# A change to a kernel

A Trainium2 kernel in Tile. Each change is traced through the code before it is run; then its result is given, and at the end why.

## The inputs

From the reference program:

~~~python
D_MODEL = 1024
BATCH = 1
SEQ = 256
DEPTH = 2
GRID_W = 64
CTX_LEN = 256
ROPE_BASE = 10000.0
N_MOD = 6
MLA_HEADS = 8
MLA_Q_RANK = 256
MLA_KV_RANK = 128
MLA_NOPE = 64
MLA_ROPE = 32
MLA_V = 64
MLA_SCALE = (MLA_NOPE + MLA_ROPE) ** -0.5
Q_BLOCK = 128
RET_HEADS = 8
RET_DK = 64
RET_DV = 64
RET_CHUNK = 128
DN_HEADS = 8
DN_DK = 128
DN_DV = 128
DN_CONV = 5
DN_CHUNK = 64
PEER_HEADS = 8
PEER_KEYS = 128
PEER_N = PEER_KEYS * PEER_KEYS
PEER_QDIM = 256
PEER_TOPK = 16
PEER_BLOCK = 128
DEEPNORM_ALPHA = (2 * DEPTH) ** 0.25
DEEPNORM_BETA = (8 * DEPTH) ** -0.25
N_EVEN = (DEPTH + 1) // 2
N_ODD = DEPTH // 2
AR_SIZES = (MLA_Q_RANK, MLA_KV_RANK, MLA_ROPE, RET_HEADS * RET_DK, RET_HEADS * RET_DK, RET_HEADS * RET_DV, RET_HEADS * RET_DV)
AR_IN = MLA_Q_RANK + MLA_KV_RANK + MLA_ROPE + 2 * RET_HEADS * RET_DK + 2 * RET_HEADS * RET_DV
AR_OUT = MLA_HEADS * MLA_V + RET_HEADS * RET_DV
DN_IN = 2 * DN_HEADS * DN_DK + 2 * DN_HEADS * DN_DV + 4 * DN_HEADS
~~~

The reference program's inputs, by name, type and shape:

~~~text
x: float32 [1, 256, 1024]
c: float32 [1, 1024]
ctx: float32 [1, 256, 1024]
c_ctx: float32 [1024]
ada_w: float32 [2, 1024, 6144]
ada_b: float32 [2, 6144]
ln1_g: float32 [2, 1024]
ln1_b: float32 [2, 1024]
ln2_g: float32 [2, 1024]
ln2_b: float32 [2, 1024]
ar_w_in: float32 [1, 1024, 2464]
mla_q_norm: float32 [1, 256]
mla_w_uq: float32 [1, 256, 768]
mla_kv_norm: float32 [1, 128]
mla_w_ukv: float32 [1, 128, 1024]
ret_gn_g: float32 [1, 512]
ar_w_out: float32 [1, 1024, 1024]
dn_w_in: float32 [1, 1024, 4128]
dn_conv: float32 [1, 5, 3072]
dn_a_log: float32 [1, 2, 8]
dn_dt_bias: float32 [1, 2, 8]
dn_norm_g: float32 [1, 128]
dn_w_out: float32 [1, 1024, 1024]
peer_w_q: float32 [2, 1024, 2048]
peer_k1: float32 [2, 8, 128, 128]
peer_k2: float32 [2, 8, 128, 128]
peer_u: float32 [2, 16384, 1024]
peer_v: float32 [2, 16384, 1024]
~~~

## The kernel

This version passes the check below. Parts that the changes do not touch are left out, as marked.

~~~python
import math
from contextlib import ExitStack
from itertools import chain, count, cycle
import numpy as np
import concourse.bass as bass
import concourse.tile as tile
from concourse import mybir
F32 = mybir.dt.float32
F32R = mybir.dt.float32r
F16 = mybir.dt.float16
I32 = mybir.dt.int32
U32 = mybir.dt.uint32
# ... lines 13 to 17 left out
P = 128
D = 1024
KD = D // P
T = 256
NTB = T // P
T2 = 2 * T
# ... lines 24 to 26 left out
NE = 128
# ... lines 28 to 31 left out
EARLY = 12, 24
# ... lines 33 to 35 left out
KLEAD = 14
STEPS = 0, 1, 1
ORDER = '30 32 20 22 24 26 34 00 02 36 04 06'
# ... lines 39 to 50 left out
def _consts():
# ... lines 52 to 100 left out
    c["own"] = (q[:, None] == np.arange(4)[None, :]).astype(np.float32)
# ... lines 102 to 104 left out
SMALL = {"ident": [P], "gt": [P], "le": [P], "lt": [P], "ge": [P], "own": [4], "par": [2], "nxt": [2, 4], "half": [2],
# ... lines 106 to 117 left out
def layout(i):
# ... lines 119 to 163 left out
    a["small"] = np.concatenate([a.pop(n).reshape(P, -1) for n in SMALL], 1)
    return a
def weave(*gens, until=None, steps=1):
    live = list(gens)
    while live:
        for g in list(live):
            if next(g, live) is live:
                live.remove(g)
        for _ in range(steps if until is not None else 0):
            next(until, None)
def pipe(gens, width, every=1):
    gens, live = list(gens), []
    for n in count():
        if not gens and not live:
            return
        if gens and len(live) < width and n % every == 0:
            live.append(gens.pop(0))
        for g in live[::-1]:
            if next(g, live) is live:
                live.remove(g)
            yield
# ... lines 185 to 187 left out
    def tile(self, *args, **kw):
        return next(self.pools).tile(*args, **kw)
# ... lines 190 to 193 left out
class Tags:
    def __init__(self, pool, **other):
        self.pool, self.other = pool, other
    def tile(self, shape, dtype, tag=None, **kw):
        pool, tag, bufs = self.other.get(tag, (self.pool, tag, kw.pop("bufs", None)))
        return pool.tile(shape, dtype, tag=tag, **{**kw, "bufs": bufs})
class Model:
# ... lines 201 to 204 left out
    def pool(self, es, name, bufs=1, space=None, side="left"):
        kw = {} if space is None else {"space": space}
        return es.enter_context(self.tc.tile_pool(name=name, bufs=bufs, side=side, reuse_waits="tile", **kw))
    def mm(self, out, l, r, start=True, stop=True):
        self.nc.tensor.matmul(out, l, r, start=start, stop=stop)
    def mm3(self, out, ls, rs, start, stop):
        m = self.mm
        m(out, ls[0], rs[0], start, False)
        m(out, ls[0], rs[1], False, False)
        m(out, ls[1], rs[0], False, stop)
    def split(self, pool, x, shape, tag, bufs=None, eng=None, hi_eng="act"):
# ... lines 216 to 230 left out
        self.c, at = {}, 0
# ... lines 232 to 252 left out
    def ada_first(self, pool, ps, xT):
# ... lines 254 to 257 left out
        for m in range(2):
            rows = pool.tile([2, D], F32, tag="adar", name=f"adar{m}", bufs=1)
            for h in range(2):
                g = 2 * m + h
                o = ps.tile([P, 512], F32, tag="ps", name=f"adap{g}")
                for k0 in range(0, KD, 4):
                    w = pool.tile([P, 4, 512], F32, tag="adaw", name=f"adaw{g}{k0}", bufs=3)
                    nc.sync.dma_start(w, self.a["ada_w"][g, :, k0:k0 + 4, :])
                    for k in range(4):
                        self.mm(o[:2, :], cc[:, k0 + k, :], w[:, k, :], k0 + k == 0, k0 + k == KD - 1)
                nc.scalar.copy(rows[:, h * 512:(h + 1) * 512], o[:2, :])
                nc.scalar.dma_start(xT[:, 2 * g:2 * g + 2, :], self.a["xT"][:, 2 * g:2 * g + 2, :])
            o = ps.tile([P, KD, 2], F32, tag="ps", name=f"adat{m}")
            for k in range(KD):
                self.mm(o[:, k, :], rows[:, k * P:(k + 1) * P], self.c["ident"][:2, :2])
# ... lines 273 to 294 left out
            o = ps.tile([P, 512], F32, tag="ps", name=f"adag{l}{m}{s}{h}")
# ... lines 296 to 299 left out
    def row_bcast(self, pool, out, col):
# ... lines 301 to 303 left out
        self.mm(out, g, self.c["ident"])
# ... lines 305 to 319 left out
    def norm_rows(self, pool, l, which, tag=None):
        rows = []
        for z in "gb":
            t = pool.tile([P, D], F32, name=f"l{z}{l}{which}", **({"tag": tag, "bufs": 2} if tag else {}))
            self.nc.gpsimd.dma_start(t, self.a[f"ln{which}_{z}"][l])
            rows.append(t)
        return rows
    def gates(self, pool, ps, l, which, streams):
        return {s: self.gate_row(pool, ps, l, 2 if which == 1 else 5, s) for s in streams}
    def norm(self, pool, x, ys, gate, z=None):
# ... lines 330 to 334 left out
        for h in range(2):
            sl = slice(h * 512, (h + 1) * 512)
            nc.vector.tensor_mul(t[:, sl], ys[h], gate[:, sl])
            if z is None:
# ... lines 339 to 344 left out
        rs = pool.tile([P, 2], F32, tag="lnrs", name=f"lnrs{n}", bufs=2)
        self.rstd(rs[:, :1], mv[:, 1:2], 1.0, "e5")
        nc.vector.scalar_tensor_tensor(rs[:, 1:], mv[:, 0:1], -1.0, rs[:, :1], ALU.mult, ALU.mult)
        nc.scalar.activation(x, t, AF.Identity, bias=rs[:, 1:], scale=rs[:, :1])
    def affine(self, eng, x, rows):
        eng.tensor_mul(x, x, rows[0])
        eng.tensor_add(x, x, rows[1])
    def modulate(self, pool, ps, l, m, x, s, hs, i0, ln):
        nc = self.nc
        sl = slice(i0 * P, (i0 + 2) * P)
# ... lines 355 to 362 left out
            o = ps.tile([P, 512], F32, tag="ps", name=f"xt{self.n}")
# ... lines 364 to 369 left out
    def norm_modulate(self, pool, ps, ln, mod, x, streams, ys, gates, hs, zs=None):
# ... lines 371 to 383 left out
    def mixer0(self, open_x, open_h):
        nc, a, c = self.nc, self.a, self.c
        es, eq, eh, ew, ep = (ExitStack() for _ in range(5))
        ps = self.pool(es, "m0ps", 8, PSUM, side="right")
        pcat = self.pool(es, "m0cat", 1, side="right")
        cat = [[pcat.tile([P, 4, T2], F32R, name=f"cat{n}{z}") for z in "hl"] for n in "ab"]
        def put(j, rows, x):
            hi, lo = cat[j // 4]
            nc.scalar.copy(hi[rows, j % 4, :], x)
            nc.vector.tensor_sub(lo[rows, j % 4, :], x, hi[rows, j % 4, :].bitcast(F32))
        pq = self.pool(eq, "m0q", 1)
        VM = pq.tile([P, 4, 512], F32, name="VM")
        rq = pq.tile([P, 4, T2], F32, name="rq")
        rk = pq.tile([P, 4, T2], F32, name="rk")
        rv = pq.tile([P, 4, 512], F32, name="rv")
        rg = pq.tile([P, 4, T2], F32, name="rg")
        kr = pq.tile([P, T2], F32, name="kr")
        ropeq = pq.tile([P, T2], F32, name="ropeq")
        cs = [pq.tile([P, 3, T2], F32R, name="cq" + z) for z in "hl"]
        ph = self.pool(eh, "m0h", 1)
        hh = ph.tile([P, KD, T2], F32R, name="h0h")
        hl = ph.tile([P, KD, T2], F32R, name="h0l")
# ... lines 406 to 412 left out
        with ExitStack() as e2:
            p = self.pool(e2, "m0ada", 1, side="right")
            xT = p.tile([P, KD, T2], F32, name="xT0")
            self.ada_first(p, ps, xT)
            ws = [weights(a["ar_in"][j], [P, KD, P], f"arw{j}") for j in range(3)]
            zs = [ps.tile([P, T2], F32, tag="ps", name=f"z{j}") for j in range(3)]
            for k in range(KD):
                for s in range(2):
                    sl = slice(s * T, (s + 1) * T)
# ... lines 422 to 429 left out
        ropek = p1.tile([P, T2], F32, name="ropek")
# ... lines 431 to 434 left out
        cq = p1.tile([P, 3, T2], F32, name="cq")
        def proj(j):
            ws = weights(a["ar_in"][j], [P, KD, P], f"arw{j}")
            o = ps.tile([P, T2], F32, tag="ps", name=f"z{j}")
# ... lines 439 to 441 left out
        def low():
            sqs = []
            for j in range(3):
                nc.scalar.copy(cq[:, j, :], zs[j])
                sq = p1.tile([P, T2], F32, tag="sq", name=f"sq{j}", bufs=3)
                nc.scalar.activation(sq, cq[:, j, :], AF.Square)
                sqs.append(sq)
            yield
            ss = ps.tile([P, 8], F32, tag="ps", name="cqss")
            for tb in range(4):
                sl = slice(tb * P, (tb + 1) * P)
                self.mm(ss[:, tb:tb + 1], sqs[0][:, sl], c["ones"][:, :1], True, False)
                self.mm(ss[:, tb:tb + 1], sqs[1][:, sl], c["ones"][:, :1], False, True)
                self.mm(ss[:, 4 + tb:5 + tb], sqs[2][:, sl], c["ones"][:, :1])
            v = p1.tile([P, 8], F32, name="cqv")
            nc.vector.tensor_scalar(v[:, :4], ss[:, :4], 1.0 / 256, 1e-6, ALU.mult, ALU.add)
            nc.vector.tensor_scalar(v[:, 4:], ss[:, 4:], 1.0 / 128, 1e-6, ALU.mult, ALU.add)
            r = p1.tile([P, 8], F32, name="cqr")
            nc.scalar.activation(r, v, AF.Sqrt)
            nc.vector.reciprocal(r, r)
            nc.vector.tensor_mul(v, v, r)
            nc.vector.tensor_mul(v, v, r)
            nc.vector.tensor_scalar(v, v, -0.5, 1.5, ALU.mult, ALU.add)
            nc.vector.tensor_mul(r, r, v)
            yield
            for b in range(2):
                o = ps.tile([P, T2], F32, tag="ps", name=f"cqb{b}")
                for tb in range(4):
                    self.row_bcast(p1, o[:, tb * P:(tb + 1) * P], r[:, b * 4 + tb:b * 4 + tb + 1])
                for i in ((0, 1), (2,))[b]:
                    g = qn[:, i:i + 1] if i < 2 else kvn
                    nc.vector.scalar_tensor_tensor(cq[:, i, :], cq[:, i, :], g, o, ALU.mult, ALU.mult)
                    nc.scalar.copy(cs[0][:, i, :], cq[:, i, :])
                    nc.vector.tensor_sub(cs[1][:, i, :], cq[:, i, :], cs[0][:, i, :].bitcast(F32))
            yield
            w = pw.tile([P, 512], F32, tag="w", name="uv", bufs=2)
            nc.sync.dma_start(w, a["uv"])
            ws = self.split(pw, w, [P, 512], "arw")
            yield
            for tb in range(4):
                o = ps.tile([P, 512], F32, tag="ps", name=f"vm{tb}")
                sl = slice(tb * P, (tb + 1) * P)
                self.mm3(o, (cs[0][:, 2, sl], cs[1][:, 2, sl]), ws, True, True)
                nc.scalar.copy(VM[:, tb, :], o)
        def key():
            o = proj(3)
            t1 = p1.tile([P, T2], F32, tag="sq", name="krt", bufs=3)
            nc.vector.tensor_mul(t1, o, ropek)
            t2 = p1.tile([P, T2], F32, tag="sq", name="krs", bufs=3)
            nc.scalar.copy(t2[64:P, :], t1[0:64, :])
            nc.vector.tensor_add(kr[64:P, :], t1[64:P, :], t2[64:P, :])
            yield
        def ret_proj(j):
            o = proj(j)
            if j >= 12:
                nc.scalar.activation(rg[:, j - 12, :], o, AF.Silu)
                yield
                return
            dst = (rq if j < 8 else rk)[:, (j - 4) % 4, :]
            nc.scalar.copy(dst, o)
            yield
            o = ps.tile([P, T], F32, tag="ps", name=f"zr{j}")
            self.mm(o, perm, dst[:, T:])
            t1 = p1.tile([P, T], F32, tag="rt", name=f"rt{j}", bufs=2)
            nc.vector.tensor_mul(t1, o, rsin)
            nc.vector.tensor_mul(dst[:, T:], dst[:, T:], rcos)
            nc.vector.tensor_add(dst[:, T:], dst[:, T:], t1)
        def ret_v():
            os = [ps.tile([P, 512], F32, tag="ps", name=f"rvp{tb}") for tb in range(4)]
            for k0 in range(0, KD, 2):
                ws = weights(a["ar_rv"][:, k0:k0 + 2, :], [P, 2, 512], f"rvw{k0}")
                for i in range(2):
                    k = k0 + i
                    for tb in range(4):
                        sl = slice(tb * P, (tb + 1) * P)
                        self.mm3(os[tb], (hh[:, k, sl], hl[:, k, sl]), (ws[0][:, i, :], ws[1][:, i, :]), k == 0, k == KD - 1)
                yield
            for tb in range(4):
                nc.scalar.copy(rv[:, tb, :], os[tb])
        with ExitStack() as e2:
            pa = self.pool(e2, "m0ada2", 1, side="right")
            self.silu_rows(pa)
            def units():
                for m in (2, 3, 4):
                    for k in range(KD):
                        self.ada_unit(pa, 0, m, k, (0, 1))
                        yield
            weave(low(), pipe([key()] + [ret_proj(j) for j in range(4, 16)], 2), units())
            weave(ret_v())
        ep.close()
        ew.close()
        eh.close()
        pr_ = self.pool(eq, "m0re", 3)
        blk = pr_.tile([P, P], F32, name="blk", bufs=1)
        nc.gpsimd.dma_start(blk, a["blk"])
# ... lines 537 to 542 stand in the diff
            nc.sync.dma_start(w[:, 2, :], a["uk"][:, h * P:(h + 1) * P])
            ws = self.split(p, w, [P, 3, P], "uqk")
            o = ps.tile([P, T2], F32, tag="ps", name=f"q{h}")
            for k in range(2):
                self.mm3(o, (ws[0][:, k, :], ws[1][:, k, :]), (cs[0][:, k, :], cs[1][:, k, :]), k == 0, k == 1)
            QT = p.tile([P, T2], F32, tag="QT", name=f"QT{h}")
            nc.vector.tensor_mul(QT, o, ropeq)
            o = ps.tile([P, T2], F32, tag="ps", name=f"k{h}")
            self.mm3(o, (ws[0][:, 2, :], ws[1][:, 2, :]), (cs[0][:, 2, :], cs[1][:, 2, :]), True, True)
            KT = p.tile([P, T2], F32, tag="KT", name=f"KT{h}")
            nc.scalar.copy(KT[0:64, :], o[0:64, :])
            nc.vector.tensor_copy(KT[64:P, :], kr[64:P, :])
            yield
            prs = []
            for s in range(2):
                nk = T * (s + 1)
                pr = p.tile([P, 2, nk], F32, tag=f"pr{s}", name=f"pr{s}{h}")
                mx = p.tile([P, 2], F32, tag="mx", name=f"mx{s}{h}", bufs=6)
                sm = p.tile([P, 2], F32, tag="sm", name=f"sm{s}{h}", bufs=6)
                os = []
                for qb in range(2):
                    q0 = s * T + qb * P
                    if s or not qb:
                        o = ps.tile([P, 512], F32, tag="ps", name=f"s{s}{h}{qb}")
                    o1 = o if s else o[:, qb * T:(qb + 1) * T]
                    self.mm(o1, QT[:, q0:q0 + P], KT[:, :nk])
                    os.append(o1)
                if s:
                    for qb in range(2):
                        nc.vector.reduce_max(mx[:, qb:qb + 1], os[qb], AX.X)
                else:
                    nc.vector.reduce_max(mx, o.rearrange("p (q k) -> p q k", q=2), AX.X)
                nc.vector.tensor_scalar_mul(mx, mx, -MLA_SCALE)
                for qb in range(2):
                    nc.scalar.activation(pr[:, qb, :], os[qb], AF.Exp, bias=mx[:, qb:qb + 1], scale=MLA_SCALE, accum_out=sm[:, qb:qb + 1])
                nc.vector.reciprocal(sm, sm)
                nc.vector.tensor_mul(pr, pr, sm.unsqueeze(2).broadcast_to([P, 2, nk]))
                prs.append(pr)
# ... lines 581 to 587 stand in the diff
                        for qb in range(2):
                            nc.tensor.transpose(o[:, i, qb * P:(qb + 1) * P], prs[s][:, qb, (kb + i) * P:(kb + i + 1) * P], c["ident"])
# ... lines 590 to 630 stand in the diff
            yield
            o = ps.tile([P, T2], F32, tag="ps", name=f"gm{hp}")
            self.mm(o, blk, of)
            nc.vector.tensor_sub(of, of, o)
            sq = p.tile([P, T2], F32, tag="gsq", name=f"gsq{hp}", bufs=2)
            nc.scalar.activation(sq, of, AF.Square)
            yield
            o = ps.tile([P, 8], F32, tag="ps", name=f"gv{hp}")
            for tb in range(4):
                self.mm(o[:, 2 * tb:2 * tb + 2], sq[:, tb * P:(tb + 1) * P], half)
            r = p.tile([P, 4, 2], F32, tag="gr", name=f"gr{hp}", bufs=2)
            self.rstd(r, o.rearrange("p (b z) -> p b z", z=2), 1.0 / 64, "e5")
            yield
            o = ps.tile([P, T2], F32, tag="ps", name=f"gb{hp}")
            for tb in range(4):
                g = p.tile([P, 2, 64], F32, tag="gbc", name=f"gbc{hp}{tb}")
                nc.vector.tensor_copy(g, r[:, tb, :].unsqueeze(2).broadcast_to([P, 2, 64]))
                self.mm(o[:, tb * P:(tb + 1) * P], g.rearrange("p z d -> p (z d)"), c["ident"])
            nc.vector.tensor_mul(of, of, o)
            nc.vector.scalar_tensor_tensor(of, of, gng[:, hp:hp + 1], rg[:, hp, :], ALU.mult, ALU.mult)
            put(4 + hp, slice(0, P), of)
        rest = pipe([retain(hp) for hp in range(4)], 2)
        weave(pipe([attend(h) for h in range(NH)], 3), until=rest)
        ea.close()
        with ExitStack() as e2:
            p = self.pool(e2, "m0o", 1, side="right")
            w = []
            for k in range(KD):
                r = p.tile([P, D], F32, tag="woutr", name=f"woutr{k}", bufs=3)
                nc.sync.dma_start(r, a["ar_out"][:, k, :])
                w.append(self.split(p, r, [P, D], f"wout{k}", eng=nc.gpsimd if k % 3 == 2 else nc.vector))
                next(rest, None)
            weave(rest)
            eq.close()
            x = open_x()
            p = self.pool(e2, "m0n", 1, side="right")
            def y(tb):
                sl = slice(tb * P, (tb + 1) * P)
                ys = []
                for h in range(2):
                    hs = slice(h * 512, (h + 1) * 512)
                    o = ps.tile([P, 512], F32, tag="ps", name=f"y{tb}{h}")
                    for k in range(KD):
                        cc = cat[k // 4]
                        self.mm3(o, (cc[0][:, k % 4, sl], cc[1][:, k % 4, sl]), (w[k][0][:, hs], w[k][1][:, hs]), k == 0, k == KD - 1)
                    ys.append(o)
                return ys
            rows = self.gates(p, ps, 0, 1, (0, 1))
            h = open_h()
            self.norm_modulate(p, ps, (0, 1), (0, 3), x, (0, 1), y, rows, h)
        es.close()
        return x, h
    def query(self, l, j, u, pool, eng):
        w = pool.tile([P, KD, P], F32, tag="ur", name="wq" + u, bufs=2)
        self.nc.sync.dma_start(w, self.a["p_wq"][l, j])
        return self.split(pool, w, [P, KD, P], "us", bufs=BUFS[l], eng=eng)
    def route(self, l, hs, parts, ps, first, pd, early, rows=None):
        nc, a, c = self.nc, self.a, self.c
        nb = sum(len(tbs) for tbs in parts)
        spread_tbs = [tb for tbs in parts for tb in tbs if rows is None or tb != rows.tb]
        wd = self.dram.tile([len(spread_tbs) * P // WG, P, NE, WG], F32, name=f"W{l}")
        es = ExitStack()
        p = self.pool(es, "rt", 1, side="right")
        V = p.tile([P, nb, NH, 2, TOPK], F32, name=f"V{l}")
        I = p.tile([P, nb, NH, 2, TOPK], U32, name=f"I{l}")
        SC = p.tile([P, nb, NH, TOPK], F32, name=f"SC{l}")
        J = p.tile([P, nb, NH, TOPK], U32, name=f"J{l}")
        p = self.pool(es, "rtw", 2, side="right")
        eq_ = ExitStack()
        pq = self.pool(eq_, "rtq", 2)
        kT = pq.tile([P, 16, P], F32, name=f"kT{l}", bufs=1)
        nc.sync.dma_start(kT, a["p_k"][l])
        def top16(pool, vals, v, i, n, nm):
            w = pool.tile([P, n], F32, tag=f"tw{n}", name="tw" + nm, bufs=2)
            nc.vector.max(v[:, 0:8], vals)
            nc.vector.max_index(i[:, 0:8], v[:, 0:8], vals)
            nc.vector.match_replace(w, v[:, 0:8], vals, -3.0e38)
            nc.vector.max(v[:, 8:16], w)
            nc.vector.max_index(i[:, 8:16], v[:, 8:16], w)
        rects = ((0, 1, 16, 0), (1, 3, 8, 16), (4, 4, 4, 40), (8, 8, 1, 56))
        def project(part, j):
            tbs = parts[part]
            n, N = len(tbs), len(tbs) * P
            ts = slice(tbs[0] * P, tbs[0] * P + N)
            u = f"{l}{part}{j}"
            ws = first[j] if part == 0 and j < len(first) else self.query(l, j, u, pd, nc.gpsimd)
            o = ps.tile([P, 512], F32, tag="ps", name="pq" + u)
            for k in range(KD):
                self.mm3(o[:, :N], (ws[0][:, k, :], ws[1][:, k, :]), (hs[0][:, k, ts], hs[1][:, k, ts]), k == 0, k == KD - 1)
            q = pq.tile([P, N], F32, tag="q", name="pqs" + u)
            nc.scalar.copy(q, o[:, :N])
            yield
            o = ps.tile([P, 512], F32, tag="ps", name="sc" + u)
            for i in range(n):
                self.mm(o[:, i * P:(i + 1) * P], q[:, i * P:(i + 1) * P], kT[:, j, :])
            S = scores[part, j] = pq.tile([P, N], F32, tag="S", name="S" + u, bufs=SB)
            nc.scalar.copy(S, o[:, :N])
        def top(part, j):
            tbs = parts[part]
            n = len(tbs)
            t0 = slice(tbs[0], tbs[0] + n)
            u = f"{l}{part}{j}"
            S = scores.pop((part, j))
            h = j // 2
            for i, tb in enumerate(tbs):
# ... lines 736 to 738 left out
            if j % 2:
                cand = pq.tile([P, n, 64], F32, tag="cand", name="cand" + u)
                for r0, nr, nl, at in rects:
                    nc.vector.tensor_tensor(cand[:, :, at:at + nr * nl].rearrange("p b (r c) -> p b r c", r=nr), V[:, t0, h, 0, r0:r0 + nr].unsqueeze(3).broadcast_to([P, n, nr, nl]), V[:, t0, h, 1, :nl].unsqueeze(2).broadcast_to([P, n, nr, nl]), ALU.add)
# ... lines 743 to 745 left out
        def choose(part):
            pr = pipe([project(part, j) for j in range(16)], 2)
# ... lines 748 to 751 left out
            while True:
                ends = [next(g, pr) is pr for g in (pr, tp)]
# ... lines 754 to 759 left out
        def decode(part):
# ... lines 761 to 763 left out
            t0, u = slice(tbs[0], tbs[0] + n), f"{l}{part}"
# ... lines 765 to 790 left out
            If = p.tile([P, n, NH, 2, TOPK], F16, tag="If", bufs=min(2, len(parts)), name="If" + u)
# ... lines 792 to 811 left out
            tr = ps.tile([P, 512], F32, tag="ps", name="tr" + t)
# ... lines 813 to 820 left out
        def spread(tb, HA):
            t = f"{l}{tb}"
            for gi in range(P // OH):
# ... lines 824 to 838 left out
                for q4 in range(OH // 4):
                    o = ps.tile([P, 512], F32, tag="ps", name=f"wp{t}{gi}{q4}")
                    for i4 in range(4):
                        x = q4 * 4 + i4
                        for z in range(2):
                            self.mm(o[:, i4 * P:(i4 + 1) * P], O[:, 1, x, :], A[:, z, x, :], z == 0, z == 1)
# ... lines 845 to 850 left out
        for part, tbs in enumerate(parts):
# ... lines 852 to 862 left out
            for i, tb in enumerate(tbs):
                if i + 1 < len(tbs):
                    slots(tbs[i + 1])
                elif rows is not None:
                    rows.choose(gates[rows.tb][0], [place(rows.tb, n) for n in range(2)], hs, ps)
# ... lines 868 to 871 left out
    class Rows:
# ... lines 873 to 879 left out
        def choose(self, g, ii, hs, ps):
# ... lines 881 to 884 left out
            ts = slice(self.tb * P, (self.tb + 1) * P)
            for h in range(2):
                o = ps.tile([P, 512], F32, tag="ps", name=f"rowt{h}")
                for i in range(4):
                    for z in range(2):
                        self.m.mm(o[:, i * P:(i + 1) * P], hs[z][:, 4 * h + i, ts].bitcast(F32), c["ident"], z == 0, z == 1)
                nc.scalar.copy(self.h[:, h * 512:(h + 1) * 512], o)
        def steps(self, pool):
            m, nc = self.m, self.m.nc
            tabs = m.a["p_ur"], m.a["p_v"][0].rearrange("n p d -> (n p) d")
            rows = {}
            def gather(z, s):
                if 0 <= s < P:
                    t = rows[z, s] = pool.tile([P, D], F32, tag="row" + "uv"[z], name=f"row{'uv'[z]}{s}", bufs=RING[z])
# ... lines 899 to 901 left out
            for s in range(P + LAG):
                if s < P:
                    u = rows.pop((0, s))
# ... lines 905 to 909 left out
                if s % 4 == 1 and 5 <= s < P + 4:
                    q = slice(s - 5, s - 1)
                    nc.vector.tensor_mul(self.g[:, q], self.g[:, q], self.act[:, q])
                v = s - LAG
                if v >= 0:
                    nc.vector.scalar_tensor_tensor(self.y, rows.pop((1, v)), self.g[:, v:v + 1], self.y, ALU.mult, ALU.add)
                yield
    class Dense:
# ... lines 918 to 924 left out
        def act(self, c, ps, tag, early=True):
# ... lines 926 to 937 left out
        def run(self, wd, done, pool, psa, psv, fill, sums=None, ready=None):
# ... lines 939 to 942 left out
            def weighted(c):
# ... lines 944 to 950 left out
                g = self.g.pop(c)
# ... lines 952 to 957 left out
            def products(c0, group, tb):
                os = []
                for h in range(2):
                    sl, hl = slice(tb * P, (tb + 1) * P), slice(h * 512, (h + 1) * 512)
                    if sums is not None:
# ... lines 963 to 967 left out
                    for i, (gs, vs) in enumerate(group):
                        first = i == 0 and (sums is not None or c0 == 0)
                        last = i + 1 == len(group) and (sums is not None or c0 + i == NE - 1)
                        m.mm3(o, (gs[0][:, sl], gs[1][:, sl]), (vs[0][:, hl], vs[1][:, hl]), first, last)
                    os.append(o)
                return os
            todo = None
            for c0 in [*range(0, NE - 2 * G, G), NE - 2 * G]:
# ... lines 976 to 981 left out
                for c in range(c0, c0 + G if c0 < NE - 2 * G else NE):
                    group.append(weighted(c))
                for tb in range(nb if todo else 0):
                    os = products(*todo, tb)
                    for h in range(2 if sums is not None else 0):
                        s = sums[:, tb, h * 512:(h + 1) * 512]
                        if todo[0] == 0:
                            nc.vector.tensor_copy(s, os[h])
                        else:
                            nc.vector.tensor_add(s, s, os[h])
# ... lines 992 to 995 left out
    def deltanet(self, hs, next_h, open_x, ahead, xt):
# ... lines 997 to 999 left out
        ps, psr = self.pool(es, "m1ps", 5, PSUM, side=side), self.pool(es, "m1pr", 3, PSUM, side=side)
        both = Both(ps, psr, ps, ps, psr, ps, psr, ps)
# ... lines 1002 to 1007 left out
        kT = p.tile([P, NH, T2], F32, name="kT")
# ... lines 1009 to 1018 left out
        def gates(pw, pv):
# ... lines 1020 to 1026 left out
            o = ps.tile([P, 512], F32, tag="ps", name="abp")
# ... lines 1028 to 1032 left out
            o = ps.tile([P, 4, 32], F32, tag="ps", name="abt")
# ... lines 1034 to 1056 left out
            for n, (mf, mb) in (("negc", ("le", "ge")), ("sfx", ("gt", "lt")), ("tot", ("ones", "ones"))):
                o = ps.tile([P, 512], F32, tag="ps", name="ds" + n)
                ov = o[:, :64].rearrange("p (b u) -> p b u", b=4)
                for d, m in enumerate((mf, mb)):
                    self.mm(ov[:, :, d * 8:d * 8 + 8], c[m], sm["g"][:, :, d * 8:d * 8 + 8])
# ... lines 1062 to 1064 left out
        def heads(kind, h0, pool, bufs, ps):
# ... lines 1066 to 1068 left out
            N = T2 - t0
# ... lines 1070 to 1072 left out
            for i in range(2):
                j = kind * 8 + h0 + i
                ws = weights(a["dn_in"][j], f"{j}")
                o = ps.tile([P, 512], F32, tag="ps", name=f"dz{j}")
                step = T if kind == 1 and h0 < 4 else N
                for s in range(0, N, step):
                    sl = slice(t0 + s, t0 + s + step)
# ... lines 1080 to 1107 left out
                    o = ps.tile([P, 4, P], F32, tag="ps", name=f"dtr{n}{i}")
# ... lines 1109 to 1116 left out
            o = ps.tile([P, 512], F32, tag="ps", name="dss" + n)
            for i in range(2):
                for tb in range(nb):
                    self.mm(o[:, i * nb + tb:i * nb + tb + 1], sq[:, i, tb * P:(tb + 1) * P], c["ones"][:, :1])
# ... lines 1121 to 1125 left out
                o = ps.tile([P, 512], F32, tag="ps", name=f"qb{n}{i}")
# ... lines 1127 to 1133 left out
        def decay(pool, tg, h0, d, n, tag, bufs):
            mr, ml = (("le", "gt"), ("ge", "lt"))[d]
            u = slice(d * 8 + h0, d * 8 + h0 + 4)
            rg = pool.tile([P, 4, P], F32, tag="rg", name="rg" + n, bufs=2)
            (nc.vector if "r" in JP else nc.gpsimd).tensor_tensor(rg, c[mr].unsqueeze(1).broadcast_to([P, 4, P]), sm["g"][:, tg, u].unsqueeze(2).broadcast_to([P, 4, P]), ALU.mult)
            o = ps.tile([P, 512], F32, tag="ps", name="gd" + n)
            self.mm(o, c[ml], rg.rearrange("p u i -> p (u i)"))
# ... lines 1141 to 1148 left out
        def inv_rows(I, h0):
            while not known.issuperset(range(h0, h0 + 4)):
                yield
            for tg in range(4):
                tsl = slice(tg * P, (tg + 1) * P)
                es4 = [decay(pr, tg, h0, d, f"{tg}{h0}{d}", "E", 2)[0] for d in range(2)]
                yield
                kk = ps.tile([P, 4, P], F32, tag="ps", name=f"kk{tg}{h0}")
                for i in range(4):
                    self.mm(kk[:, i, :], kT[:, h0 + i, tsl], kT[:, h0 + i, tsl])
# ... lines 1159 to 1164 left out
                for b in range(4):
                    sl = slice(b * 32, b * 32 + 32)
# ... lines 1167 to 1189 left out
        def inv_join(I, h0, tg, d):
# ... lines 1191 to 1194 left out
            u = slice(u0, u0 + 4)
            n = f"{h0}{tg}{d}"
            def ji(b, w):
                j, i = slice(b, b + w), slice(b + w, b + 2 * w)
# ... lines 1199 to 1204 left out
            spread(X[:, tg, u, :], TX.unsqueeze(2).broadcast_to([P, 4, 4, 32]), c["own"], nc.gpsimd if "X" in JP else nc.vector)
# ... lines 1206 to 1209 left out
            o = ps.tile([P, 4, 32], F32, tag="ps", name="y" + n)
            for q in range(4):
                self.mm(o[:, q, :], O[:, q, :], TD[:, q, :])
            nc.scalar.copy(Y, o)
            yield
            o = ps.tile([P, 4, P], F32, tag="ps", name="x" + n)
            o2 = ps.tile([P, 4, 32], F32, tag="ps", name="t" + n)
            for q in range(4):
                self.mm(o2[:, q, :], X[:, tg, u0 + q, :], Y[:, q, :])
                self.mm(o[:32, q, :], Y[:, q, :], X[:, tg, u0 + q, :])
            for b in (0, 64):
                j, i = ji(b, 32)
                cc = slice(32, 64) if d else slice(0, 32)
# ... lines 1223 to 1227 left out
            o = ps.tile([P, 4, 64], F32, tag="ps", name="yy" + n)
            for q in range(4):
                self.mm(o[i, q, :], BT[j, q, i], TC[j, q, :])
            nc.scalar.copy(Y[i], o[i])
            yield
            o = ps.tile([P, 4, 64], F32, tag="ps", name="xx" + n)
            for q in range(4):
                self.mm(o[j, q, :], Y[i, q, :], X[i, tg, u0 + q, i])
            nc.scalar.mul(X[j, tg, u, i], o[j], -1.0)
        def joins(I, h0):
            return pipe([inv_join(I, h0, tg, d) for tg in range(4) for d in range(2)], 6)
# ... lines 1239 to 1241 left out
        for I, h0 in ((IA, 0), (IB, 4)):
            I.BT = pi.tile([P, 4, 8, P], F32, name=f"BT{h0}")
        IA.X = XA
        with ExitStack() as er:
            pr = self.pool(er, "dnr", 1, side=side)
            rest = after(KLEAD, pipe([heads(int(o[0]), int(o[1]), pv, 3, psr) for o in ORDER.split()], 3, 2))
            with ExitStack() as ek:
                pk = self.pool(ek, "dnk", 1)
                weave(pipe([heads(1, h0, pk, 4, both) for h0 in range(0, NH, 2)], 4, 2), gates(pk, pv), inv_rows(IA, 0), until=rest)
            weave(inv_rows(IB, 4), until=rest, steps=STEPS[0])
        pi = self.pool(ei, "dns", 1, side=side)
        for z, I in enumerate((IA, IB)):
            I.work = [pi.tile([P, 32, 32], F32, tag="sv", name=f"{n}{z}", bufs=6) for n in ("L", "Tt", "tm")]
        weave(inv_solve(IA, 0, nc.vector), until=rest, steps=STEPS[1])
        pj = self.pool(ei, "dnj", 1, side=side)
        weave(inv_solve(IB, 1, SOLVE(nc)), joins(IA, 0), until=rest, steps=STEPS[2])
        weave(rest)
        ew.close()
        ps = both
# ... lines 1261 to 1265 left out
        def queries(tb, h0):
            tg = 2 + tb
            es4 = []
            for d in range(2):
                n = f"q{tb}{h0}{d}"
                u = slice(d * 8 + h0, d * 8 + h0 + 4)
                E, rg = decay(px, tg, h0, d, n, "E", 3)
                es4.append(E)
                o = ps.tile([P, 512], F32, tag="ps", name="gr" + n)
                self.mm(o, c["ones"], rg.rearrange("p u i -> p (u i)"))
# ... lines 1276 to 1278 left out
            qk = ps.tile([P, 4, P], F32, tag="ps", name=f"qk{tb}{h0}")
            for i in range(4):
                self.mm(qk[:, i, :], kT[:, h0 + i, tg * P:(tg + 1) * P], qT[:, h0 + i, tb * P:(tb + 1) * P])
            for d in range(2):
                u = slice(d * 8 + h0, d * 8 + h0 + 4)
                nc.vector.tensor_mul(AT[:, tb, u, :], qk, es4[d])
            yield
        def recur(s, d, h0):
            for step in range(NTB):
                tb = step if d == 0 else NTB - 1 - step
                tg = 2 * s + tb
                tsl = slice(tg * P, (tg + 1) * P)
                u0 = d * 8 + h0
                u = slice(u0, u0 + 4)
                n = f"{s}{step}{d}{h0}"
                zero = s == 0 and step == 0
                last = s == 1 and step == NTB - 1
                if not last:
                    o = ps.tile([P, 4, P], F32, tag="ps", name="kt" + n)
# ... lines 1298 to 1305 left out
                else:
                    o = ps.tile([P, 4, P], F32, tag="ps", name="ks" + n)
                    for q in range(4):
                        self.mm(o[:, q, :], kT[:, h0 + q, tsl], S[:, u0 + q, :])
# ... lines 1310 to 1313 left out
                o = ps.tile([P, 4, P], F32, tag="ps", name="tr" + n)
                for q in range(4):
                    self.mm(o[:, q, :], (IB if h0 else IA).X[:, tg, d * 4 + q, :], R[:, q, :])
# ... lines 1317 to 1319 left out
                if not last:
                    so = ps.tile([P, 4, P], F32, tag="ps", name="s" + n)
                    for q in range(4):
                        self.mm(so[:, q, :], kd[:, q, :], vn[:, q, :])
                if s:
                    o = ps.tile([P, 4, P], F32, tag="ps", name="o" + n)
                    for q in range(4):
                        self.mm(o[:, q, :], S[:, u0 + q, :], QD[:, tb, u0 + q, :], True, False)
                        self.mm(o[:, q, :], vn[:, q, :], AT[:, tb, u0 + q, :], False, True)
                    osl = slice(tb * P, (tb + 1) * P)
# ... lines 1330 to 1335 left out
                elif not last:
# ... lines 1337 to 1346 left out
        weave(*[recur(0, d, 4) for d in range(2)], pipe([queries(tb, h0) for h0 in (0, 4) for tb in range(NTB)], 2))
# ... lines 1348 to 1353 left out
        rows = self.norm_rows(pn, 0, 2)
        for i in range(2):
            self.affine(nc.gpsimd, xl[:, i, :], rows)
# ... lines 1357 to 1362 left out
        def gated(h):
# ... lines 1364 to 1366 left out
            o = ps.tile([P, 4], F32, tag="ps", name=f"oss{h}")
            for i in range(4):
                self.mm(o[:, i:i + 1], sq[:, i, :], c["ones"][:, :1])
# ... lines 1370 to 1372 left out
            o = ps.tile([P, 512], F32, tag="ps", name=f"orb{h}")
# ... lines 1374 to 1380 left out
            for k in (h, h + 1):
# ... lines 1382 to 1384 left out
                for tb in range(NTB):
                    for hf in range(2):
                        if k == 0:
                            ys.append(ps.tile([P, 512], F32, tag="ps", name=f"yo{tb}{hf}"))
                        sl, hl = slice(tb * P, (tb + 1) * P), slice(hf * 512, (hf + 1) * 512)
                        self.mm3(ys[tb * 2 + hf], (yh[:, k, sl], yl[:, k, sl]), (ws[0][:, hl], ws[1][:, hl]), k == 0, k == KD - 1)
        self.dbg("oT", oT)
        weave(pipe([gated(h) for h in range(0, NH, 2)], 3))
# ... lines 1393 to 1397 left out
def build(nc, tc, a, out, dbg=None, upto="all"):
    es = ExitStack()
    with es:
# ... lines 1401 to 1404 left out
        def open_x():
            t = m.pool(es, "x").tile([P, 4, D], F32, name="x")
            nc.sync.dma_start(t, a["x"])
            xs.append(t)
# ... lines 1409 to 1415 left out
        pools0, pools1, first = [], [], []
        def ahead(l, pools):
            pools.append(m.pool(e2, f"dense{l}", 1))
            first[:] = [m.query(l, j, f"{l}0{j}", pools[0], nc.vector) for j in range(2)]
        def first_h():
            h = pair(m.pool(eh, "hp0", 1), T2, "hp0")
# ... lines 1422 to 1426 left out
        ep, ps = phase("r0ps")
        ROW = 3
        rows = m.Rows(m, ROW, m.pool(ed, "rows", 1, side="right"))
        dense = m.Dense(m, 0, h, 3, *pools0, EARLY[0])
        wd = m.route(0, h, ((0, 1, 2, 3),), ps, first, dense.p, lambda: dense.early(e2, ps), rows)
# ... lines 1432 to 1435 left out
        steps = rows.steps(m.pool(ed, "rowring", 1, side="right"))
        ea = ExitStack()
        pa = m.pool(ea, "ada1", 1, side="right")
        units = [(0, 5, k, (0, 1)) for k in range(KD)] + [(1, mm, k, (0, 1) if mm < 2 else (1,)) for mm in range(6) for k in range(KD)]
        fill = {}
        for i, u in enumerate(units):
            fill.setdefault(12 + 2 * i, []).append(lambda u=u: m.ada_unit(pa, *u))
        kept = {}
        def affine():
            rows = m.norm_rows(pa, 0, 1, "adat")
            for t in x[:4]:
                m.affine(nc.gpsimd, t, rows)
# ... lines 1448 to 1453 left out
        for i in range(P + LAG):
            fill.setdefault(8 + i * 112 // (P + LAG), []).append(lambda: next(steps))
        last = dense.run(wd, EARLY[0], *pools, fill)
        def ys(tb):
            return [rows.y[:, i * 512:(i + 1) * 512] for i in range(2)] if tb == ROW else last(tb)
# ... lines 1459 to 1471 left out
        with ed:
            ep, ps = phase("r1ps")
            dense = m.Dense(m, 1, h, 2, *pools1, EARLY[1])
            wd = m.route(1, h, ((0, 1),), ps, first, dense.p, lambda: dense.early(e2, ps))
# ... lines 1476 to 1480 left out
            rows = m.norm_rows(pn, 1, 2)
            gates = m.gates(pn, psm, 1, 2, (1,))
            def affine():
                rows = m.norm_rows(pn, 1, 1)
                for t in x[2:4]:
                    m.affine(nc.gpsimd, t, rows)
            last = dense.run(wd, EARLY[1], *pools, {2: [affine]})
            for tb in range(2):
                m.norm(pn, x[2 + tb], last(tb), gates[1])
                for h, eng in enumerate((nc.vector, nc.gpsimd)):
                    hs = slice(h * 512, (h + 1) * 512)
                    m.affine(eng, x[2 + tb][:, hs], [r[:, hs] for r in rows])
# ... lines 1493 to 1505 left out
~~~

## The check

Each version is built for the chip and then run in the instruction-level simulator with its race detector on. The run must end, and the outputs must be finite and agree with the reference within bounds. A version can fail by a data race, a semaphore race, a deadlock, NaN or inf, wrong values, a read of memory that it has not written, or a refusal by the build. The simulator fills memory that was never written with NaN and refuses most reads of bytes that still belong to an earlier tile. Tile gives a tile its slot at its first write; tiles of one tag take their slots in the order in which the code first writes them, while other ready work may be reordered; a deadlock over slots is found when the kernel is built.

## Change 1, to the kernel above

~~~diff
--- before.py
+++ after.py
@@ -537,6 +537,7 @@
         half, gng = c["half"], c["gn_g"]
         ea = ExitStack()
         p = self.pool(ea, "m0at", 3)
+        first = []
         def attend(h):
             w = p.tile([P, 3, P], F32, tag="uqk", name=f"uqk{h}")
             nc.sync.dma_start(w[:, :2, :], a["uq"][:, :, h * P:(h + 1) * P])
@@ -581,7 +582,7 @@
                 yield
             pTs = []
             for s in range(2):
-                pT = p.tile([P, 2 * (s + 1), T], F32, tag=f"pT{s}", name=f"pT{s}{h}")
+                pT = p.tile([P, 2 * (s + 1), T], F32, tag=f"pT{s}", name=f"pT{s}{h}", bufs=4)
                 for kb in range(0, 2 * (s + 1), 2):
                     o = ps.tile([P, 2, T], F32, tag="ps", name=f"pt{s}{h}{kb}")
                     for i in range(2):
@@ -590,41 +591,49 @@
                     nc.scalar.copy(pT[:, kb:kb + 2, :], o)
                 pTs.append(pT)
                 yield
-            r0 = (h % 2) * 64
-            rows = slice(r0, r0 + 64)
+            if h % 2 == 0:
+                first.append(pTs)
+                return
+            both = (first.pop(0), pTs)
             o = ps.tile([P, T2], F32, tag="ps", name=f"oa{h}")
             for s in range(2):
                 nk = 2 * (s + 1)
                 for kb in range(nk):
-                    self.mm(o[rows, s * T:(s + 1) * T], VM[:, kb, h * 64:(h + 1) * 64], pTs[s][:, kb, :], kb == 0, kb == nk - 1)
-            put(h // 2, rows, o[rows])
+                    for z in range(2):
+                        self.mm(o[z * 64:z * 64 + 64, s * T:(s + 1) * T], VM[:, kb, (h - 1 + z) * 64:(h + z) * 64], both[z][s][:, kb, :], kb == 0, kb == nk - 1)
+            put(h // 2, slice(0, P), o)
             yield
         def retain(hp):
             p = pr_
-            oo = None
+            dec = []
             for z in range(2):
                 h = 2 * hp + z
-                ds = p.tile([P, 2, T], F32, tag="ds", name=f"ds{h}", bufs=2)
+                ds = p.tile([P, 2, T], F32, tag="ds", name=f"ds{h}", bufs=3)
                 nc.sync.dma_start(ds, a["dself"][h])
-                dc = p.tile([P, 2, T], F32, tag="dc", name=f"dc{h}", bufs=2)
+                dc = p.tile([P, 2, T], F32, tag="dc", name=f"dc{h}", bufs=3)
                 nc.sync.dma_start(dc, a["dctx"][h])
-                rows = slice(z * 64, z * 64 + 64)
+                dec.append((ds, dc))
+            rows = [slice(z * 64, z * 64 + 64) for z in range(2)]
+            oo = None
+            for s, b0, own in ((0, 0, 0), (1, 0, 1), (1, 2, 0)):
+                os = [ps.tile([P, 2, T], F32, tag="ps", name=f"rs{hp}{z}{s}{b0}") for z in range(2)]
+                for sb in range(2):
+                    k0 = (b0 + sb) * P
+                    for z in range(2):
+                        self.mm(os[z][:, sb, :], rk[rows[z], hp, k0:k0 + P], rq[rows[z], hp, s * T:(s + 1) * T])
                 sds = []
-                for s, b0, dec in ((0, 0, ds), (1, 0, dc), (1, 2, ds)):
-                    o = ps.tile([P, 2, T], F32, tag="ps", name=f"rs{h}{s}{b0}")
-                    for sb in range(2):
-                        k0 = (b0 + sb) * P
-                        self.mm(o[:, sb, :], rk[rows, hp, k0:k0 + P], rq[rows, hp, s * T:(s + 1) * T])
-                    sd = p.tile([P, 2, T], F32, tag="sd", name=f"sd{h}{s}{b0}", bufs=6)
-                    nc.vector.tensor_mul(sd, o, dec)
-                    sds.append((s, b0, sd))
-                    yield
+                for z in range(2):
+                    sd = p.tile([P, 2, T], F32, tag="sd", name=f"sd{hp}{z}{s}{b0}", bufs=6)
+                    nc.vector.tensor_mul(sd, os[z], dec[z][own])
+                    sds.append(sd)
+                yield
                 if oo is None:
                     oo = ps.tile([P, T2], F32, tag="ps", name=f"or{hp}")
-                for s, b0, sd in sds:
-                    for sb in range(2):
-                        first, last = sb == 0 and b0 == 0, sb == 1 and (s == 0 or b0 == 2)
-                        self.mm(oo[rows, s * T:(s + 1) * T], rv[:, b0 + sb, h * 64:(h + 1) * 64], sd[:, sb, :], first, last)
+                for sb in range(2):
+                    first, last = sb == 0 and b0 == 0, sb == 1 and (s == 0 or b0 == 2)
+                    for z in range(2):
+                        h = 2 * hp + z
+                        self.mm(oo[rows[z], s * T:(s + 1) * T], rv[:, b0 + sb, h * 64:(h + 1) * 64], sds[z][:, sb, :], first, last)
                 yield
             of = p.tile([P, T2], F32, tag="of", name=f"of{hp}", bufs=2)
             nc.scalar.copy(of, oo)
~~~

### Trace

1. The diff, hunk by hunk.
   - Hunk 1 adds a Python list `first = []` in `mixer0`, beside pool `m0at` (default 3 bufs).
   - Hunk 2 gives tags `pT0` and `pT1` `bufs=4` instead of 3. The tiles are [128, 2, 256] and [128, 4, 256] fp32, 2 KiB and 4 KiB per partition.
   - Hunk 3, `attend`: an even head parks `pTs` in `first` and returns. An odd head pops them, fills one PSUM tile `oa{h}` for both heads, and calls `put` on 128 rows.
   - Hunk 3, `retain`: both heads' `ds` and `dc` are loaded at the start, with bufs 2 to 3 on each tag. Two `rs` PSUM tiles are taken per trip, `sd` stays at 6 bufs, and `oo` is now accumulated over three trips.

2. Names. `retain` assigns `first, last = ...`, so `first` is local there and does not touch the outer list. `attend` only calls `first.append` and `first.pop(0)`, so it reads the outer list. `both` and `rows` are local in their generators.

3. Does `first.pop(0)` ever meet an empty or wrong list? Each head makes call 1 (q/k), calls 2 and 3 (scores), calls 4 and 5 (pT), and call 6 (park or join).
   - With width 3, heads 0, 1 and 2 start at rounds 0, 1 and 2. Head 0 parks at round 5 and head 1 pops at round 6.
   - Head 3 starts at round 6. Head 2 parks at round 7 and head 3 pops at round 11.
   - Heads 4 and 5 start at rounds 8 and 9. They park at 13 and pop at 14.
   - Heads 6 and 7 start at rounds 13 and 14, parking at 18 and popping at 19.

   The list never holds more than one entry, so every pair is right.

4. pT slots. Head 4's `pT0` is written at round 11, while heads 0 and 1 were consumed at round 6. Four slots cover this.

5. `oa` values and PSUM bits. For h=1, z=0 reads VM columns 0:64 into rows 0:64, and z=1 reads columns 64:128 into rows 64:128. Each half owns two quadrants, and the Trainium skill's page "PSUM — Partial Sum Buffer" says that a starting matmul clears the bits of its bank over only the quadrants it writes. Interleaving the two z groups is therefore harmless. The s=1 start comes after the s=0 group is complete, and clearing bits leaves data alone. Contraction covers all 128 partitions, so the two writers are column tiles rather than different row tiles. `put` has one PSUM input and one SBUF input on the vector engine, which is legal.

6. `oo` flags. Trips are (0,0,0), (1,0,1), (1,2,0). Start is true at sb=0 with b0=0: once for s=0 and once for s=1. The (1,2) trip continues the s=1 columns with no start in between. The s=0 group ended in trip 1. The sums come out as before.

7. `rs` matmuls use row tiles at partitions 0 and 64. Do they share a bank? `os` holds two tiles of 2×256×4 = 2048 bytes each, so each row tile has its own bank.

8. PSUM slots. Across a yield, `attend` holds none, and each `retain` holds at most its `oo`. Two retains hold 2, and one call adds a pair of `rs`, making 4 of 8. No shortage arises on this tag.

9. `ds` slots, run by hand. `rest = pipe([retain(hp) for hp in range(4)], 2)` steps `live[::-1]`.
   - Round 0: hp0 call 1 writes ds0, dc0, ds1, dc1, then the rs tiles, then sd tiles A0 and A1 from ds0 and ds1, then yields.
   - Round 1: hp1 is appended and steps first. Its call 1 writes ds2, dc2, ds3, dc3. After that hp0 does call 2 (the first `oo` matmuls).

   Tag `ds` has `bufs=3`, so ds0, ds1 and ds2 fill it and ds3 needs one of them released.

10. Can one be released before ds3 is needed? The trip tuple's `own` is 0, 1, 0, and `dec[z][own]` with own 0 is `ds`. So ds0 and ds1 are read again in the third trip (1,2,0), which is hp0's call 5. ds2 belongs to hp1 and is last read in hp1's call 5. No `ds` tile is finished before hp0's call 5.

11. May hp0's call 5 run ahead of hp1's call 1? Scheduling may move ready work, so program order alone does not settle this. The `sd` tag does. In code order its first writes are A0 and A1 (hp0 trip 1), B0 and B1 (hp1 trip 1), then hp0's trip-2 pair, hp1's trip-2 pair, and hp0's trip-3 pair. Tiles of one tag are first written in that order. B1 is `tensor_mul(sd, os[1], dec[1][0])`, which reads ds3. The hp0 trip-3 pair, which alone frees ds0 and ds1, must come after B1.

12. The cycle is therefore: the ds3 load waits for a `ds` slot. The slot waits for hp0's trip-3 `tensor_mul`. That is held behind the first write of B1. B1 waits for the ds3 load. Six `sd` slots do not help, since the block is on order rather than on space.

13. Could the `dc` tag escape? dc0 and dc1 are read in trip 2, and dc3 is likewise the fourth tile on three slots. Trip 2's `sd` pair for hp0 also lies behind B1, so dc3 is stuck too, though ds3 alone already closes the cycle.

14. Did the earlier layout have this hold? Each head loaded its own `ds`, so two live generators held two tiles on two slots. The next load, for hp0's second head, came in code after its first head's last `sd` had been written. Loading both heads at the start raises the simultaneous need to four, and the diff supplies three.

15. Space. Growth is 2 + 4 KiB for pT and 2 + 2 KiB for `ds`/`dc`, 10 KiB in all. The constants and modulation tiles live in lines left out, so the total cannot be formed here.

16. Weighing. The `attend` pairing, the PSUM flags and the banks hold. The slot cycle on `ds` is fixed by code order, needs no timing, and appears on the first two rounds of `rest`. The forecast is a deadlock over slots, found while the kernel is being built. A space refusal is a smaller possibility that the printed lines do not decide.

Verdict before the run: it deadlocks (chance of passing: 4 in 100).

### Result

The version deadlocked.

~~~text
DeadlockException: Deadlock detected!
Tile ds3_1283 (needed by I-1284, InstDMACopy from kernel.py::612) is waiting for a slot of tag 'ds' of pool 'm0re' (bufs=3); all of that tag's slots are held by ds0_1238, ds1_1242, ds2_1279.
Tile dc3_1285 (needed by I-1286, InstDMACopy from kernel.py::614) is waiting for a slot of tag 'dc' of pool 'm0re' (bufs=3); all of that tag's slots are held by dc0_1240, dc1_1244, dc2_1281.
Tile uqkh60_1926 (needed by I-1928, InstActivation from kernel.py::221) is waiting for a slot of tag 'uqkh' of pool 'm0at' (bufs=3); all of that tag's slots are held by uqkh57_1523, uqkh58_1659, uqkh59_1719.
Tile s111_1409 (needed by I-1410, InstMatmult from kernel.py::209) is waiting for a slot of tag 'ps' of pool 'm0ps' (bufs=8); all of that tag's slots are held by or0_1309, or1_1337, rs0010_1354, rs0110_1355, rs1010_1378, rs1100_1288, rs1110_1379, s110_1407.
If the tiles on a line above must be live at the same time, raise bufs= for their tag or give some of them another tag.
  line 1511, in kernel: with tile.TileContext(nc) as tc:
~~~

## Trying a fix

Steps 9 to 13 found it: ds3 and dc3, of tags with bufs=3 in m0re, wait behind ds0-ds2 and dc0-dc2. With two live retains staggered as here, `ds` needs four slots, and four on `dc` as well cover every table they load. At most four sd tiles await matmuls, so dropping two sd slots pays for the two added.

~~~diff
--- before.py
+++ after.py
@@ -609,7 +609,7 @@
             for z in range(2):
                 h = 2 * hp + z
-                ds = p.tile([P, 2, T], F32, tag="ds", name=f"ds{h}", bufs=3)
+                ds = p.tile([P, 2, T], F32, tag="ds", name=f"ds{h}", bufs=4)
                 nc.sync.dma_start(ds, a["dself"][h])
-                dc = p.tile([P, 2, T], F32, tag="dc", name=f"dc{h}", bufs=3)
+                dc = p.tile([P, 2, T], F32, tag="dc", name=f"dc{h}", bufs=4)
                 nc.sync.dma_start(dc, a["dctx"][h])
                 dec.append((ds, dc))
@@ -624,5 +624,5 @@
                 sds = []
                 for z in range(2):
-                    sd = p.tile([P, 2, T], F32, tag="sd", name=f"sd{hp}{z}{s}{b0}", bufs=6)
+                    sd = p.tile([P, 2, T], F32, tag="sd", name=f"sd{hp}{z}{s}{b0}", bufs=4)
                     nc.vector.tensor_mul(sd, os[z], dec[z][own])
                     sds.append(sd)
~~~

Width 2 gives at most four live ds, dc and sd tiles, so each new tile needs only releases earlier in code; the uqkh and ps waits should go too. Space stays level: two tiles of 2 KiB added, two removed. While m0o is open, cat, m0q, m0re and m0o take about 198 KiB, and the left-out constants add to that. Space is the main risk. Chance of passing: 86 in 100.

The patched version passed the check.

The run confirms that the slot stall is gone, with the `uqkh` and `ps` waits, and that the space fits; the patched version was not run on a chip. The patch cures the fault for the check and keeps the pairing and both up-front loads. It gives up two spare `sd` slots. Neither that cut nor the fourth `dc` slot is proven necessary. The 198 KiB rests partly on the left-out body of `split`.

## Why change 1 failed

Tile first writes the tiles of one tag in code order, a rule from the stated check. A slot is therefore lost to a waiting tile when its release is ordered behind a product that reads that tile. Before the change, each live `retain` held one head's tables, so two slots per tag were enough, and the next head's load came in code after the last `sd` of the head before.

On a chip. The build stops while the instructions are being ordered, so no program exists and nothing reaches a chip.

The trace in hindsight. The forecast and its cause were right. Steps 9 to 12 decided it. Step 13's second stuck tag, `dc`, is confirmed by the message; it waits on the `ds` cycle and is not a cycle of its own, since no `sd` ahead of the release reads dc3.

Step 8 is false in "No shortage arises on this tag": the message shows all 8 slots of `ps` held and another tile waiting. Its count of 4 followed code order at the yields and left out work already started. The shortage was a consequence of the stall: the patched version leaves `ps` as it was and builds.

Step 15 left the space total open because it rests on left-out lines. The patched version asks as much as the failing one, 10 KiB per partition more than the kernel before the change, and passes, so space was no obstacle.

To carry over. When a pipelined generator is changed to load several tiles of one tag up front, count the tiles all live generators hold before the first release, and check whether that release is ordered, for instance through another shared tag's first writes, behind the tile still waiting for a slot.
